# A change to a kernel

A Trainium2 kernel in raw Bass. Each change is traced through the code before it is run; then its result is given, and at the end why.

## The inputs

From the reference program:

~~~python
D_MODEL = 1024
BATCH = 1
SEQ = 1024
DEPTH = 1
N_MIXERS = 3
CHUNK = 64
Q_BLOCK = 128
RMS_EPS = 1e-6
LN_EPS = 1e-5
CONV_WIDTH = D_MODEL
CONV_K = 31
FOX_HEAD_DIM = 64
FOX_HEADS = D_MODEL // FOX_HEAD_DIM
FOX_WIDTH = FOX_HEADS * FOX_HEAD_DIM
SSM_WIDTH = D_MODEL
SSM_GROUP = 16
SSM_GROUPS = SSM_WIDTH // SSM_GROUP
SSM_STATE = 64
DT_MIN = 1e-3
DT_MAX = 1e-1
N_CONV_LAYERS = len(range(0, DEPTH, N_MIXERS))
N_FOX_LAYERS = len(range(1, DEPTH, N_MIXERS))
N_SSM_LAYERS = len(range(2, DEPTH, N_MIXERS))
kernel_name = "interleaved_conv_fox_s5_trunk"
~~~

The reference program's inputs, by name, type and shape:

~~~text
x: float32 [1, 1024, 1024]
norm_g: float32 [1, 1024]
a_w_in: float32 [1, 1024, 3072]
a_conv_w: float32 [1, 31, 1024]
a_conv_b: float32 [1, 1024]
a_ln_g: float32 [1, 1024]
a_ln_b: float32 [1, 1024]
a_w_out: float32 [1, 1024, 1024]
b_w_in: float32 [0, 1024, 4112]
b_f_bias: float32 [0, 16]
b_q_norm: float32 [0, 64]
b_k_norm: float32 [0, 64]
b_w_out: float32 [0, 1024, 1024]
c_w_in: float32 [0, 1024, 2048]
c_log_dt: float32 [0, 64]
c_a_re: float32 [0, 64, 64]
c_a_im: float32 [0, 64, 64]
c_b_re: float32 [0, 64, 64, 16]
c_b_im: float32 [0, 64, 64, 16]
c_c_re: float32 [0, 64, 16, 64]
c_c_im: float32 [0, 64, 16, 64]
c_d: float32 [0, 1024]
c_w_glu: float32 [0, 1024, 1024]
c_b_glu: float32 [0, 1024]
c_w_out: float32 [0, 1024, 1024]
~~~

## The kernel

This version passes the check below. Parts that the changes do not touch are left out, as marked.

~~~python
from contextlib import ExitStack
import concourse.bass as bass
from concourse import mybir
F32 = mybir.dt.float32
F32R = mybir.dt.float32r
ALU = mybir.AluOpType
ACT = mybir.ActivationFunctionType
P = 128
HALF = 512
RMS_EPS = 1e-6
LN_EPS = 1e-5
STAGES = [("ab", 0), ("ab", 1), ("ab", 2), ("ab", 3), ("ab", 4), ("ab", 5), ("ab", 6), ("ab", 7),
          ("g", 0), ("g", 1), ("g", 2), ("g", 3), ("g", 4), ("g", 5), ("g", 6), ("g", 7)]
POOL_TILES = (1, 4)
VECTOR_TILES = (0, 2, 3, 5, 6, 7)
CHAINS = ("odd", "before", "sum")
ROUNDS = [(chain, k) for k in range(1, 16) for chain in CHAINS if (chain, k) != ("before", 15)]
SUM_LAG = 2
LAGGED = [(chain, k - SUM_LAG * (chain == "sum")) for k in range(1, 16 + SUM_LAG) for chain in CHAINS
          if 0 < k - SUM_LAG * (chain == "sum") < 15 + (chain != "before")]
LAGGED.insert(LAGGED.index(("odd", 15)) + 2, ("y_odd", 0))
SHARED_TILE = 7
SHARED = [step for step in LAGGED if step[0] not in ("before", "y_odd")] + [("less", 0), ("y_odd", 0), ("y_even", 0)]
CONV_TRANSPOSES = {(9, 1): [(2, 0), (2, 1)],
                   (11, 1): [(1, 0), (1, 1)],
                   (13, 0): [(3, 0), (3, 1)],
                   (16, 0): [(5, 0), (5, 1)],
                   (18, 1): [(6, 0), (6, 1)],
                   (20, 0): [(4, 0), (4, 1)]}
# ... lines 30 to 38 stand in the diff
            14: (161, 161, 177), 15: (177, 184, 190), 16: (190, 190, 208), 17: (208, 208, 225),
            18: (225, 225, 243), 19: (243, 243, 262), 20: (262, 262, 268), 21: (268, 268, 268),
            22: (268, 268, 268), 23: (268, 268, 268)}
FIRSTS_BY = {2: (0, 3), 3: (0, 3), 4: (3, 3), 5: (3, 3),
             6: (5, 6), 7: (6, 6), 8: (6, 6), 9: (8, 9),
             10: (9, 9), 11: (9, 9), 12: (11, 12), 13: (12, 12),
             14: (12, 12), 15: (12, 15), 16: (15, 15), 17: (15, 15),
             18: (16, 17), 19: (17, 17), 20: (17, 17), 21: (17, 17),
             22: (17, 17), 23: (17, 17)}
FIRST_AFTER = (0, 0, 0, 14, 14, 16, 35, 36, 38, 52, 53, 55, 74, 75, 77, 93, 94)
PRODUCTS_BY = {2: (0, 0), 3: (0, 0), 4: (0, 7), 5: (10, 14),
               6: (16, 20), 7: (24, 27), 8: (30, 33), 9: (37, 41),
               10: (43, 47), 11: (47, 47), 12: (53, 56), 13: (60, 64),
               14: (67, 70), 15: (73, 77), 16: (79, 84), 17: (87, 91),
               18: (94, 96), 19: (100, 104), 20: (108, 109), 21: (109, 109),
               22: (109, 109), 23: (109, 109)}
W_LO_AT = {5: 0, 6: 0, 7: 4, 8: 11, 9: 17, 10: 24, 11: 30, 12: 38, 13: 44, 14: 47,
           15: 53, 16: 61, 17: 67, 18: 74, 19: 81, 20: 88, 21: 95, 22: 103, 23: 108}
BOTH_AT = ((0, 5), (0, 6), (11, 9), (24, 11), (38, 12), (47, 15), (61, 17), (74, 19))
HALF_ORDER = {0: (1, 0), 1: (1, 0), 4: (1, 0), 5: (1, 0)}
RAW_ORDER = ((0, 1), (0, 0), (1, 0))
ROW_ORDER = (4, 5, 6, 7, 0, 1, 2, 3)
ROWS_BEFORE = {2: (4,), 3: (5,), 4: (6,), 5: (7,)}
DIAGS_BEFORE = {5: (4, 5, 6), 6: (7,)}
SPREAD_AT = {1: (0, 4), 0: (3, 0, 3)}
CK = 4
V_SOURCE = ((0, 0), (4, 0), (0, 0), (4, 1), (4, 1), (0, 1), (4, 0))
V_SLOT = ((0, 0), (4, 0), (0, 1), (4, 1), (0, 0), (4, 0), (0, 1))
V_SUM = {2: 0, 5: 1, 4: 2, 6: 3}
W_OPS = [("lo", 0, 0), ("lo", 0, 1), ("lo", 1, 0), ("lo", 1, 1),
         ("22-12", 2, 0), ("22-12", 2, 1), ("lo", 2, 0), ("lo", 2, 1), ("+11", 4, 0), ("+11", 4, 1),
         ("21-", 3, 0), ("21-", 3, 1), ("lo", 3, 0), ("lo", 3, 1), ("lo", 4, 0), ("lo", 4, 1),
# ... lines 71 to 77 stand in the diff
         for part in (("22", "12") if (b, q) == (5, 3) else ADDS[b])]
POST = {post: n + 1 for n, post in enumerate(POSTS)}
EARLIER_ADD = {(b, part, q): max([i for i in range(b) if (i, part, min(q, 3)) in POST], default=None)
               for b, part, q in POSTS}
FIRST_PIECES = ((0, 0), (1, 0), (0, 1), (1, 1))
PIECES_BEFORE = {0: (0,), 1: (1,), 4: (2,), 5: (3,)}
FIRST_TERMS = ((0, 0, 0), (0, 0, 2), (1, 0, 0), (0, 0, 1), (1, 0, 1), (0, 1, 0), (1, 1, 0), (1, 0, 2),
               (0, 1, 2), (1, 1, 2), (0, 1, 1), (1, 1, 1))
WARM_UPS = 10
def gated_conv_layer(nc, x, x_t, w_in, w_out, per_channel, identity, out):
    T, D = x.shape
    NT, KC = T // P, D // P
    HT = (per_channel.shape[1] // KC - 4) // 2
    PAD = HT - 1
    NH = T // HALF
    TPH = HALF // P
    UNITS = [m for kind, j in STAGES for m in ([("b", j), ("a", j)] if kind == "ab" else [("g", j)])]
    NU = len(UNITS)
    PART = {"a": 0, "b": 1, "g": 2}
    Q = HALF // 2
    STEPS = [(j, *step) for j in VECTOR_TILES
             for step in (SHARED if j == SHARED_TILE else [*LAGGED, ("less", 0), ("y_even", 0)])]
    STEP = {step: n + 1 for n, step in enumerate(STEPS)}
    STEP_END = {j: STEP[j, "y_even", 0] for j in VECTOR_TILES}
# ... lines 102 to 115 left out
    with ctx:
        def sb(name, shape, dt=F32, into=ctx):
            return into.enter_context(nc.sbuf_tensor(name, shape, dt))
        def sem(name):
            return ctx.enter_context(nc.semaphore(name))
        nat = sb("nat", [P, NT, D])
# ... lines 122 to 153 left out
        for slot in (3, 0, 1, 2):
            if slot == 0:
                sb("wb_gap", [P, 2 * KC * P])
            wb[slot] = [sb(f"wb_{part}{slot}", [P, CK, HALF], F32R) for part in ("hi", "lo")]
# ... lines 158 to 163 left out
        xt_in = [[sem(f"xt_in{h}{k}") for k in range(KC)] for h in range(NH)]
# ... lines 165 to 169 left out
        diag_ready = [sem(f"diag_ready{h}") for h in range(NH)]
# ... lines 171 to 197 left out
        sums_done = sem("sums_done")
        ct_ready = sem("ct_ready")
        ct_copied = sem("ct_copied")
        stats_ready = sem("stats_ready")
        mv_ready = sem("mv_ready")
        veps_ready = sem("veps_ready")
        rstd_ready = sem("rstd_ready")
        mean_spread = sem("mean_spread")
        rstd_spread = sem("rstd_spread")
        rstd_copied = sem("rstd_copied")
        y_centred = sem("y_centred")
        z_dve = sem("z_dve")
        z_pool = sem("z_pool")
        actv_ready = sem("actv_ready")
        v_ready = sem("v_ready")
        vhi_ready = sem("vhi_ready")
        vlo_ready = sem("vlo_ready")
        wo_in = [[sem(f"wo_in{which}{i}") for i in range(2)] for which in "ab"]
        wb_hi = sem("wb_hi")
        wb_done = sem("wb_done")
        vsum_ready = sem("vsum_ready")
        product_ready = sem("product_ready")
        post_done = sem("post_done")
        y_out = sem("y_out")
        def half_order(m):
            return HALF_ORDER.get(m, (0, 1))
        PASSES = [(0, 1), (1, 1), (0, 0), (1, 0), (2, 0), (3, 0), (2, 1), (3, 1)]
        PASSES += [(m, h) for m in range(4, NU) for h in half_order(m)]
        JOBS = []
        for m, h in PASSES:
            JOBS += [("unit", m, h)]
            JOBS += MID_TRANSPOSES.get((m, h), [])
            JOBS += [("conv", *jh) for jh in CONV_TRANSPOSES.get((m, h), [])]
        TURN = {job: n % 4 for n, job in enumerate(JOBS)}
        LATE = [("unit", m, h) for m, h in PASSES if m >= NU - 2]
        for n, job in enumerate(LATE):
            TURN[job] = TURN[LATE[n % 2]]
        GATED = [("gated", k, h) for h in range(NH) for k in range(KC)]
        FREE = [bank for bank in range(4) if bank not in (TURN[LATE[0]], TURN[LATE[1]])]
        for n, job in enumerate(GATED):
# ... lines 238 to 245 left out
        DVE_SCALES = [(k, h) for h in range(NH) for k in range(KC) if k not in POOL_SCALES[h]]
        Z_COUNT = {(k, h): sum(len(POOL_SCALES[i]) for i in range(h)) + POOL_SCALES[h].index(k) + 1
                   for h in range(NH) for k in POOL_SCALES[h]}
# ... lines 249 to 264 left out
        def w_source(b, i):
            return w_raw("a" if b in W_IN_A else "b", i)
        def w_pair(b, i):
            return [part[:, 2 * i:2 * i + 2, :].rearrange("p k n -> p (k n)") for part in wb[b % 4]]
# ... lines 269 to 290 left out
        def vsum_count(b, k):
            return CK * V_SUM[b] + k + 1
        def out_part(part, t, cols=slice(0, HALF)):
            row, n = TPH * (part[0] == "2") + t, int(part[1]) - 1
# ... lines 295 to 297 left out
        def release(job):
            what, n, h = job
            if what == "unit":
# ... lines 301 to 307 left out
                return g_read, NH * j + h + 1
# ... lines 309 to 314 left out
        def arrival(j, h):
            return NH * j + 1 + half_order(UNITS.index(("a", j))).index(h)
# ... lines 317 to 322 left out
        def first_columns(part):
            return slice(part * KC * P // 2, (part + 1) * KC * P // 2)
        def first_ks(part):
            return slice(part * KC // 2, (part + 1) * KC // 2)
# ... lines 327 to 353 left out
        def _(sp):
            def load_rows(t):
                sp.dma_start(sgate[:, t, :], x[t * P:(t + 1) * P, :]).then_inc(x_sq_in[t], 16)
            def load_columns(h, k):
                sp.dma_start(nat[:, k, half(h)], x_t[h, k]).then_inc(xt_in[h][k], 16)
            def load_weights(m):
                kind, j = UNITS[m]
                sp.dma_start(raw[:, m % 2, :], w_in[PART[kind], j]).then_inc(raw_in[m % 2], 16)
            def load_first_weights(i):
                m, part = FIRST_PIECES[i]
                kind, j = UNITS[m]
                cols = first_columns(part)
                sp.dma_start(raw[:, m, cols], w_in[PART[kind], j, :, cols]).then_inc(w_first_in[i], 16)
# ... lines 367 to 370 left out
            sp.dma_start(ident[:], identity).then_inc(ident_in, 16)
            for k in range(KC):
# ... lines 373 to 375 left out
                if k == 5:
                    sp.wait_ge(w_first_lo, 3)
                    load_weights(2)
            for t in range(TPH):
                load_rows(t)
                if t == 2:
                    sp.wait_ge(w_first_lo, 4)
                    load_weights(3)
            for m in range(4, NU):
                if m == 5:
                    sp.wait_ge(w3lo_ready, 1)
                else:
                    sp.wait_ge(wlo_ready, max(m - 4, 1))
                load_weights(m)
            def load_w_out(which, i, n, kp):
                sp.dma_start(w_raw(which, i).rearrange("p (k n) -> p k n", k=2),
                             w_out[n, 2 * kp + i]).then_inc(wo_in["ab".index(which)][i], 16)
            def load_x(h):
                for t in range(TPH * h, TPH * (h + 1)):
                    sp.wait_ge(actv_ready, KC + t + 1)
                    sp.dma_start(nat[:, t, :], x[t * P:(t + 1) * P, :]).then_inc(x_in[t], 16)
            def store(part, t, cols=slice(0, HALF)):
                row, n = TPH * (part[0] == "2") + t, int(part[1]) - 1
                sp.dma_start(out[row * P:(row + 1) * P, n * HALF + cols.start:n * HALF + cols.stop],
                             out_part(part, t, cols)).then_inc(y_out, 16)
            sp.wait_ge(wlo_ready, NU - 4)
            load_w_out("b", 0, 0, 0)
            sp.wait_ge(wlo_ready, NU - 3)
            load_w_out("a", 0, 0, 1)
            sp.wait_ge(steps_done, len(STEPS))
            sp.wait_ge(sums_done, len(SUMS))
            load_w_out("b", 1, 0, 0)
            load_w_out("a", 1, 0, 1)
            for i in range(2):
                sp.wait_ge(wb_done, W_OP["lo", 0, i])
                load_w_out("b", i, 1, 0)
            for i in range(2):
                sp.wait_ge(wb_done, W_OP["lo", 1, i])
                load_w_out("a", i, 1, 1)
            for i in range(2):
                sp.wait_ge(wb_done, W_OP["22-12", 2, i])
                load_w_out("b", i, 0, 0)
            load_x(0)
            for i in range(2):
                sp.wait_ge(wb_done, W_OP["+11", 4, i])
                load_w_out("b", i, 0, 1)
            load_x(1)
            for i in range(2):
                sp.wait_ge(wb_done, W_OP["lo", 3, i])
                load_w_out("b", i, 1, 0)
            for i in range(2):
                sp.wait_ge(wb_done, W_OP["lo", 4, i])
                load_w_out("a", i, 0, 0)
            for q in range(TPH):
                sp.wait_ge(post_done, POST[1, "11", q])
                store("11", q)
            for i in range(2):
                sp.wait_ge(wb_done, W_OP["12-11", 5, i])
                load_w_out("a", i, 1, 1)
            for q in range(TPH):
                sp.wait_ge(post_done, POST[4, "21", q])
                store("21", q)
            for q in range(TPH):
                sp.wait_ge(post_done, POST[5, "22", q])
                store("22", q)
            for q in range(TPH + 1):
                sp.wait_ge(post_done, POST[6, "12", q])
                store("12", min(q, TPH - 1), piece_columns(6, q))
            sp.wait_ge(y_out, 16 * (NH * NT + 1))
        @block.tensor
        def _(pe):
            def spread_rms(h):
                for i in range(TPH):
                    pe.wait_ge(diag_ready[h], i + 1)
                    ins = nc.tensor.matmul(rms_spread(h)[:, i * P:(i + 1) * P], ones[:], diag(h, i), start=True, stop=True)
# ... lines 451 to 485 left out
            def project(m, h):
# ... lines 487 to 491 left out
                for k in range(KC):
# ... lines 493 to 498 left out
                    if (m, h, k) in MEAN_SPREAD_AT:
                        spread_mean(MEAN_SPREAD_AT[m, h, k])
                    if (m, h, k) in RSTD_SPREAD_AT:
                        spread_rstd(RSTD_SPREAD_AT[m, h, k])
# ... lines 503 to 519 left out
                                           start=True, stop=True)
                ins.then_inc(mean_spread, 1)
            def spread_rstd(h):
                pe.wait_ge(rstd_ready, h + 1)
                for i in range(TPH):
                    t = TPH * h + i
                    ins = nc.tensor.matmul(norm_spread(h, 1)[:, i * P:(i + 1) * P],
                                           rstd[:, t:t + 1].to_broadcast([P, P]), ident[:], start=True, stop=True)
                ins.then_inc(rstd_spread, 1)
            def product_terms(b, q, k):
                k0, h = V_SLOT[b]
                rows = slice(h * HALF + min(q, TPH - 1) * P, h * HALF + (min(q, TPH - 1) + 1) * P)
                for i, (v, w) in enumerate(terms(x_hi, x_lo, *wb[b % 4])):
                    ins = nc.tensor.matmul(product_bank(b, q), v[:, k0 + k, rows], w[:, k, piece_columns(b, q)],
                                           start=(k == 0 and i == 0 and continued(b, q) is None),
                                           stop=(k == CK - 1 and i == 2),
                                           skip_group_check=continued(b, q) is not None)
                if k == CK - 1:
                    ins.then_inc(product_ready, 1)
            def wait_operands(b, k):
                pe.wait_ge(vlo_ready, CK * b + k + 1)
                pe.wait_ge(wb_done, W_OP["lo", b, k // 2])
            def read_norm(h, what):
                if what == 0:
                    pe.wait_ge(y_centred, KC * (h + 1))
                else:
                    pe.wait_ge(z_dve, Z_COUNT[max(kh for kh in DVE_SCALES if kh[1] == h)])
                    pe.wait_ge(rstd_copied, h + 1)
            def out_product(b):
                for q in range(TPH + (b == 6)):
                    if b == 0 and q < 2 or b == 1 and q < 2:
                        read_norm(b, q)
                    elif b == 0:
                        pe.wait_ge(*release(LAST[LEFT[q - 2]]))
                    elif b == 1:
                        pe.wait_ge(post_done, POST[1, "11", q - 2])
                    elif b == 2 and q < 2:
                        pe.wait_ge(*release(LAST[FREE[q]]))
                    elif b == 6 and q >= TPH - 1:
                        pe.wait_ge(post_done, POST[4, ADDS[4][-1], q - TPH + 1])
                    else:
                        earlier = {2: 1, 3: 2, 4: 0, 5: 3, 6: 5}[b]
                        pe.wait_ge(post_done, POST[earlier, ADDS[earlier][-1], q])
                    for k in range(CK):
# ... lines 564 to 578 left out
        def _(act):
# ... lines 580 to 584 left out
            def split_raw(h, k):
                act.wait_ge(xt_in[h][k], 16)
                nc.scalar.activation(x_hi[:, k, half(h)], nat[:, k, half(h)], ACT.Copy,
                                     scale=norm_g[:, k:k + 1]).then_inc(xhi_raw, 1)
            def split_first(i):
                m, part = FIRST_PIECES[i]
                act.wait_ge(w_first_in[i], 16)
                nc.scalar.activation(w_hi[:, m, first_ks(part), :].rearrange("p k n -> p (k n)"),
                                     raw[:, m, first_columns(part)], ACT.Copy).then_inc(w_first_hi, 1)
            def rms_diagonal(t):
                act.wait_ge(ident_in, 16)
                act.wait_ge(rms_ready, rms_count(t))
                nc.scalar.activation(diag(t // TPH, t % TPH), ident[:], ACT.Copy,
                                     scale=rms[:, t:t + 1]).then_inc(diag_ready[t // TPH], 1)
            def copy_rms(h):
                act.wait_ge(rms_all_ready, NH - h)
# ... lines 601 to 615 left out
            def count_used(m):
                kind, _ = UNITS[m]
                act.wait_ge(unit_ready[kind], NH * nth(kind, m))
            def read_unit(m, h):
                kind, j = UNITS[m]
                act.wait_ge(unit_ready[kind], arrival(j, h) if kind == "b" else NH * (nth(kind, m) - 1) + h + 1)
# ... lines 622 to 628 left out
            def first_tap(n):
                j, chain = FIRSTS[n]
                act.wait_ge(u_ready, NH * (j + 1))
# ... lines 632 to 634 left out
                if 2 <= use < 4:
                    act.wait_ge(hn_ready, NH * KC)
# ... lines 637 to 639 left out
                nc.scalar.activation(chain_bank(j, chain), chain_in(j, chain, 0), ACT.Identity,
                                     scale=tap(j, chain, 0), bias=bias(j, chain)).then_inc(firsts_ready, 1)
            def product(n):
                j, chain, k = PRODUCTS[n]
                if k == 0:
                    act.wait_ge(u_ready, NH * (j + 1))
# ... lines 646 to 655 left out
                nc.scalar.activation(dst, chain_in(j, chain, k), ACT.Identity, scale=tap(j, chain, k),
# ... lines 657 to 665 left out
            def split_w_out(b, i):
# ... lines 667 to 670 left out
                else:
                    act.wait_ge(wb_done, W_OP[{2: "22-12", 3: "21-", 4: "+11", 5: "12-11"}[b], b, i])
                if b == 3:
                    count_used(NU - 1)
                if b > 3:
                    act.wait_ge(product_ready, product_count(b - 4, TPH - 1))
                nc.scalar.activation(w_pair(b, i)[0], w_source(b, i), ACT.Copy).then_inc(wb_hi, 1)
            def copy_rstd(h):
                act.wait_ge(rstd_spread, h + 1)
                nc.scalar.activation(rstd_row(h), norm_spread(h, 1), ACT.Copy).then_inc(rstd_copied, 1)
            def act_norm(k, h):
                act.wait_ge(z_pool if k in POOL_SCALES[h] else z_dve, Z_COUNT[k, h])
                wait_bank(act, ("gated", k, h))
                nc.scalar.activation(by_parity(bank(("gated", k, h))), y_half(k, h), ACT.Silu, scale=ln_g[:, k:k + 1],
                                     bias=ln_b[:, k:k + 1]).then_inc(actv_ready, 1)
            def split_v(b, k):
                if b in V_SUM:
                    act.wait_ge(vsum_ready, vsum_count(b, k))
                else:
                    k0, h = V_SOURCE[b]
                    act.wait_ge(v_ready, KC * h + k0 + k + 1)
                if b in (2, 3):
                    count_used(NU - 1)
                if b > 3:
                    act.wait_ge(product_ready, product_count(b - 4, TPH - 1))
                nc.scalar.activation(v_pair(b, k)[0], v_raw(b, k), ACT.Copy).then_inc(vhi_ready, 1)
# ... lines 697 to 742 left out
            read_unit(2, 1)
            act.wait_ge(taps_ready, 2)
            made, begun = 0, 2
            for m in range(2, NU):
                if 2 < m < NU - 2:
                    split_w(m + 2)
                for i, h in enumerate(half_order(m)):
                    while made < PRODUCTS_BY[m][i] or begun < FIRSTS_BY[m][i]:
                        if begun < FIRSTS_BY[m][i] and (made == PRODUCTS_BY[m][i] or FIRST_AFTER[begun] <= made):
                            first_tap(begun)
                            begun += 1
                        else:
                            product(made)
                            made += 1
                    if (m, h) == (NU - 3, 1):
                        act.wait_ge(steps_done, len(STEPS))
                        act.wait_ge(sums_done, len(SUMS))
# ... lines 760 to 779 stand in the diff
                    if m == NU - 3 and h == 1:
                        split_w_out(0, 1)
                        for i in range(2):
                            split_w_out(1, i)
# ... lines 784 to 794 stand in the diff
                split_v(2, k)
            act_norm(6, 1)
            act_norm(7, 1)
            for k in range(CK):
                split_v(3, k)
            for i in range(2):
                split_w_out(3, i)
            for i in range(2):
                split_w_out(4, i)
            for k in range(CK):
                split_v(4, k)
            for b in (5, 6):
                for k in range(CK):
                    split_v(b, k)
                for i in range(2):
                    split_w_out(b, i)
        @block.vector
        def _(dve):
            nc.vector.memset(ones[:], 1.0).then_inc(ones_ready, 1)
# ... lines 814 to 822 left out
            def make_hn(h, k):
                if k == 0:
                    dve.wait_ge(rms_copied, NH - h)
# ... lines 826 to 828 left out
            def split_raw(h, k):
                dve.wait_ge(xhi_raw, col_order(h, k) + 1)
                nc.vector.scalar_tensor_tensor(x_lo[:, k, half(h)], nat[:, k, half(h)], norm_g[:, k:k + 1],
                                               x_hi[:, k, half(h)].bitcast(F32), ALU.mult,
                                               ALU.subtract).then_inc(xlo_raw, 1)
            def split_first(i):
                m, part = FIRST_PIECES[i]
                dve.wait_ge(w_first_hi, i + 1)
                nc.vector.tensor_tensor(w_lo[:, m, first_ks(part), :].rearrange("p k n -> p (k n)"),
                                        raw[:, m, first_columns(part)],
                                        w_hi[:, m, first_ks(part), :].rearrange("p k n -> p (k n)").bitcast(F32),
                                        ALU.subtract).then_inc(w_first_lo, 1)
            def finish_w_lo():
                dve.wait_ge(whi_ready, 2)
                nc.vector.tensor_tensor(w_lo[:, 0, :, :].rearrange("p k n -> p (k n)"), raw[:, 1, :],
                                        w_hi[:, 0, :, :].rearrange("p k n -> p (k n)").bitcast(F32),
                                        ALU.subtract).then_inc(w3lo_ready, 1)
            def scale_gate(j, h):
                dve.wait_ge(unit_ready["b"], arrival(j, h))
                dve.wait_ge(rms_copied, NH - h)
# ... lines 849 to 871 left out
            def step(n):
                j, chain, k = STEPS[n]
                if chain == "less":
                    dve.wait_ge(steps_done, STEP[j, "sum", HT - 1])
                    ins = nc.vector.tensor_tensor(y_part(j, 0), chain_bank(j, "sum"), odd_sum[:], ALU.subtract)
                elif chain == "y_odd":
                    dve.wait_ge(steps_done, STEP[j, "odd", HT - 1])
                    before = chain_bank(j, "before")
                    if j == VECTOR_TILES[0]:
                        dve.wait_ge(xlo_pool, NH * KC)
# ... lines 882 to 885 left out
                elif chain == "y_even":
                    dve.wait_ge(steps_done, STEP[j, "less", 0])
                    before = pool_sum("before") if j == SHARED_TILE else chain_bank(j, "before")
                    ins = nc.vector.tensor_tensor(y_part(j, 0)[:, 1:HALF], y_part(j, 0)[:, 1:HALF],
                                                  before[:, 0:HALF - 1], ALU.subtract)
# ... lines 891 to 894 left out
                        dve.wait_ge(steps_done, STEP[j, chain, k - 1])
                    dst = chain_bank(j, chain)
                    if (chain, k) == ("odd", HT - 1):
                        dst = odd_sum[:]
                    ins = nc.vector.scalar_tensor_tensor(dst, chain_in(j, chain, k), tap(j, chain, k),
                                                         chain_bank(j, chain), ALU.mult, ALU.add)
                ins.then_inc(steps_done, 1)
            def take_stats(g, tiles=range(NT)):
                dve.wait_ge(ct_copied, max(CT[j, tiles[-1] // TPH] for j in CONV_ORDER[2 * g:2 * g + 2]))
                for t in tiles:
                    nc.vector.bn_stats(stats[:, t, g, :], rows[:, t, :]).then_inc(stats_ready, 1)
            def moments(h):
                dve.wait_ge(stats_ready, NT * (KC // 2 - 1) + TPH * (h + 1))
                for t in range(TPH * h, TPH * (h + 1)):
                    nc.vector.bn_aggr(mean_var[:, t, :],
                                      stats[:, t, :, :].rearrange("p g s -> p (g s)")).then_inc(mv_ready, 1)
            def centre(k, h):
                dve.wait_ge(mean_spread, h + 1)
                nc.vector.tensor_tensor(y_half(k, h), y_half(k, h), by_parity(norm_spread(h, 0)),
                                        ALU.subtract).then_inc(y_centred, 1)
            def scale(k, h):
                if k in POOL_SCALES[h]:
                    return
                dve.wait_ge(rstd_copied, h + 1)
                dve.wait_ge(y_centred, KC * h + k + 1)
                nc.vector.tensor_tensor(y_half(k, h), y_half(k, h), by_parity(norm_spread(h, 1)),
                                        ALU.mult).then_inc(z_dve, 1)
            def gate(k, h):
                n = KC * h + k
                dve.wait_ge(actv_ready, n + 1)
                dve.wait_ge(g_read, NH * k + h + 1)
                nc.vector.tensor_tensor(sgate[:, k, half(h)], bank(("gated", k, h)), sgate[:, k, half(h)],
                                        ALU.mult).then_inc(v_ready, 1)
            def split_v(b, k):
                dve.wait_ge(vhi_ready, CK * b + k + 1)
                hi, lo = v_pair(b, k)
                nc.vector.tensor_tensor(lo, v_raw(b, k), hi.bitcast(F32), ALU.subtract).then_inc(vlo_ready, 1)
            def sum_v(b, k):
                if b == 2:
                    dve.wait_ge(v_ready, KC + k + 1)
                    dve.wait_ge(vlo_ready, k + 1)
                    operands = v_raw(0, k), v_raw(5, k), ALU.subtract
                elif b == 5:
                    dve.wait_ge(v_ready, KC + CK + k + 1)
                    dve.wait_ge(vsum_ready, vsum_count(2, k))
                    operands = v_raw(5, k), v_raw(3, k), ALU.add
                elif b == 4:
                    dve.wait_ge(vlo_ready, 3 * CK + k + 1)
                    dve.wait_ge(vsum_ready, vsum_count(5, k))
                    operands = v_raw(3, k), v_raw(2, k), ALU.subtract
                else:
                    dve.wait_ge(vsum_ready, vsum_count(4, k))
                    dve.wait_ge(vlo_ready, CK + k + 1)
                    operands = v_raw(1, k), v_raw(4, k), ALU.subtract
                nc.vector.tensor_tensor(v_raw(b, k), *operands).then_inc(vsum_ready, 1)
            def post(b, part, q):
                dve.wait_ge(product_ready, product_count(b, q))
                tile = min(q, TPH - 1)
                earlier = EARLIER_ADD[b, part, q]
                if earlier is None:
                    dve.wait_ge(x_in[TPH * (part[0] == "2") + tile], 16)
                else:
                    dve.wait_ge(post_done, POST[earlier, part, tile])
                total = out_part(part, tile, piece_columns(b, q))
                nc.vector.tensor_tensor(total, product_bank(b, q), total, ALU.add).then_inc(post_done, 1)
            def posts(b, columns=range(TPH + 1)):
                for post_b, part, q in POSTS:
                    if post_b == b and q in columns:
                        post(b, part, q)
            split_first(0)
            dve.wait_ge(chan_in, 16)
            for k in range(KC):
                if k > 0:
                    for i in PIECES_BEFORE.get(k, ()):
                        split_first(i)
                split_raw(1, k)
            nc.vector.tensor_tensor(w_sum[:], w_even, w_odd, ALU.add).then_inc(taps_ready, 1)
            nc.vector.tensor_tensor(bias_twice[:], conv_b, conv_b, ALU.add).then_inc(taps_ready, 1)
            for k in range(KC):
                for t in DIAGS_BEFORE.get(k, ()):
                    rms_diagonal(t)
                split_raw(0, k)
            scale_gate(0, 1)
# ... lines 978 to 997 left out
            for m in range(2, NU):
                while done < STEPS_BY[m][0]:
                    step(done)
                    done += 1
                if m > 2 and UNITS[m - 1][0] == "a":
                    conv_in(m - 1, half_order(m - 1)[1])
                while done < STEPS_BY[m][1]:
                    step(done)
                    done += 1
                if UNITS[m][0] == "a" and m > 3:
                    conv_in(m, half_order(m)[0])
                while done < STEPS_BY[m][2]:
                    step(done)
                    done += 1
                for g in STATS_AT.get(m, []):
                    take_stats(g)
            assert done == len(STEPS)
# ... lines 1015 to 1054 stand in the diff
            for k in range(CK):
                split_v(4, k)
            posts(2, (3,))
            for k in range(CK):
                split_v(5, k)
                sum_v(6, k)
            for k in range(CK):
                split_v(6, k)
            for b in range(3, 7):
                posts(b)
        @block.gpsimd
        def _(pool):
            def inverse_deviation(h):
                part = slice(TPH * h, TPH * (h + 1))
                pool.wait_ge(mv_ready, TPH * (h + 1))
                nc.gpsimd.tensor_scalar(var_eps[:, part], mean_var[:, part, 1], 1.0, LN_EPS, ALU.mult,
                                        ALU.add).then_inc(veps_ready, 1)
                pool.wait_ge(veps_ready, h + 1)
                nc.gpsimd.tensor_tensor(rstd[:, part], var_eps[:, part], half_neg[:, part],
                                        ALU.pow).then_inc(rstd_ready, 1)
            def inverse_rms(tiles):
                part = slice(tiles[0], tiles[-1] + 1)
                done = rms_count(tiles[0])
                pool.wait_ge(sumsq_ready, ROW_ORDER.index(tiles[-1]) + 1)
                nc.gpsimd.tensor_scalar(mean_sq[:, part], mean_sq[:, part], 1.0 / D, RMS_EPS, ALU.mult,
                                        ALU.add).then_inc(ms_ready, 1)
                pool.wait_ge(ms_ready, done)
                nc.gpsimd.tensor_tensor(rms[:, part], mean_sq[:, part], half_neg[:, part],
                                        ALU.pow).then_inc(rms_ready, 1)
            def finish_x_lo(h, k):
                pool.wait_ge(xhi_ready, col_order(h, k) + 1)
                nc.gpsimd.tensor_tensor(x_lo[:, k, half(h)], nat[:, k, half(h)], x_hi[:, k, half(h)].bitcast(F32),
                                        ALU.subtract).then_inc(xlo_pool, 1)
            def finish_w_lo(m):
                pool.wait_ge(whi_ready, m - 1)
                nc.gpsimd.tensor_tensor(w_lo[:, m % 3, :, :].rearrange("p k n -> p (k n)"), raw[:, m % 2, :],
                                        w_hi[:, m % 3, :, :].rearrange("p k n -> p (k n)").bitcast(F32),
                                        ALU.subtract).then_inc(wlo_ready, 1)
            def scale(k, h):
                pool.wait_ge(rstd_copied, h + 1)
                pool.wait_ge(y_centred, KC * h + k + 1)
                nc.gpsimd.tensor_tensor(y_half(k, h), y_half(k, h), by_parity(rstd_row(h)), ALU.mult).then_inc(z_pool, 1)
            def w_out_op(what, b, i):
                source = w_source(b, i)
                if what == "lo":
                    pool.wait_ge(wb_hi, 2 * b + i + 1)
                    hi, lo = w_pair(b, i)
                    ins = nc.gpsimd.tensor_tensor(lo, source, hi.bitcast(F32), ALU.subtract)
                elif what == "22-12":
                    pool.wait_ge(wo_in[0][i], 32)
                    pool.wait_ge(wo_in[1][i], 32)
                    ins = nc.gpsimd.tensor_tensor(source, source, w_raw("b", i), ALU.subtract)
                elif what == "+11":
                    pool.wait_ge(wo_in[1][i], 48)
                    pool.wait_ge(wb_done, W_OP["lo", 2, i])
                    ins = nc.gpsimd.tensor_tensor(source, source, w_raw("b", i), ALU.add)
                elif what == "21-":
                    pool.wait_ge(wo_in[1][i], 64)
                    pool.wait_ge(wb_done, W_OP["+11", 4, i])
                    ins = nc.gpsimd.tensor_tensor(source, source, w_raw("a", i), ALU.subtract)
                else:
                    pool.wait_ge(wo_in[1][i], 80)
                    pool.wait_ge(wo_in[0][i], 48)
                    ins = nc.gpsimd.tensor_tensor(source, source, w_raw("a", i), ALU.subtract)
                ins.then_inc(wb_done, 1)
            def add_lanes(j):
                pool.wait_ge(u_ready, NH * (j + 1))
                nc.gpsimd.tensor_tensor(u[:, j % 4, 2, PAD:], u[:, j % 4, 0, PAD:], u[:, j % 4, 1, PAD:],
                                        ALU.add).then_inc(both_ready, 1)
            def add_up(n):
                j, chain, k = SUMS[n]
                if chain == "less":
                    pool.wait_ge(sums_done, SUM[j, "sum", HT - 1])
                    ins = nc.gpsimd.tensor_tensor(pconv[:, 0, :], pconv[:, 0, :], pconv[:, 1, :], ALU.subtract)
# ... lines 1129 to 1131 left out
                elif chain == "y_even":
                    ins = nc.gpsimd.tensor_tensor(y_part(j, 0), pconv[:, 0, :], pool_before[:, 0:HALF], ALU.subtract)
# ... lines 1134 to 1154 left out
            finish_w_lo(4)
            for k in range(KC):
                finish_x_lo(0, k)
            due, summed = 5, 1
            for n in range(len(SUMS) + 1):
                while due < NU and n >= W_LO_AT[due] or summed < KC and (n, due) >= BOTH_AT[summed]:
                    if summed < KC and (n, due) >= BOTH_AT[summed]:
                        add_lanes(summed)
                        summed += 1
                    else:
                        finish_w_lo(due)
                        due += 1
                if n == len(SUMS):
                    break
                add_up(n)
            assert (due, summed) == (NU, KC)
            w_out_op(*W_OPS[0])
# ... lines 1172 to 1181 stand in the diff
                w_out_op(*op)
def kernel(**inputs):
    import numpy as np
    import concourse.bacc as bacc
    from concourse.bass_utils import run_bass_kernel_spmd
    def arr(name):
        return np.asarray(inputs[name])
    x = arr("x")[0]
    T, D = x.shape
    KC = D // P
    x = x.reshape(T // HALF, HALF // 2, 2, D).transpose(0, 2, 1, 3).reshape(T, D)
    x_t = x.T.reshape(KC, P, T // HALF, HALF).transpose(2, 0, 1, 3)
    w_in, w_out = arr("a_w_in")[0], arr("a_w_out")[0]
    conv_w = arr("a_conv_w")[0]
    w_in = w_in.reshape(KC, P, 3, KC, P).transpose(2, 3, 1, 0, 4).reshape(3, KC, P, KC * P)
    w_out = w_out.reshape(KC // 2, 2, P, D // HALF, HALF).transpose(3, 0, 2, 1, 4)
    def by_channel(v):
# ... lines 1199 to 1215 left out
~~~

## The check

Each version is built for the chip and then run in the instruction-level simulator with its race detector on. The run must end, and the outputs must be finite and agree with the reference within bounds. A version can fail by a data race, a semaphore race, a deadlock, NaN or inf, wrong values, a read of memory that it has not written, or a refusal by the build. The simulator fills memory that was never written with NaN and refuses most reads of bytes that still belong to an earlier tile. The race detector takes semaphore waits and drains, with what follows from them, as order. Queue order serves between TensorE's matmuls and transposes, except in the row-tile case below; on another engine it does not order a compute instruction's write after an earlier compute instruction's read, whatever the distance. It also counts as data races, when nothing orders them, two engines on one PSUM bank and 32-partition quadrant, reads included; two matmuls from different row tiles of one tiling mode into one bank and quadrant; and two Pool instructions in which different Q7 cores both read or both write the same 16 partitions, the cores being counted from each operand's start partition. A wait on an engine's compute instruction covers its earlier compute instructions. Most reads of SBUF or PSUM bytes last written under another tensor's name are refused, padding included.

## Change 1, to the kernel above

~~~diff
--- before.py
+++ after.py
@@ -30,9 +30,9 @@
 MID_TRANSPOSES = {(6, 1): [("conv", 0, 0), ("conv", 0, 1)],
                   (21, 1): [("conv", 7, 0), ("conv", 7, 1)]}
 STATS_AT = {10: [0], 14: [1], 19: [2]}
-MEAN_SPREAD_AT = {(22, 0, 4): 0, (22, 0, 7): 1}
-RSTD_SPREAD_AT = {(22, 1, 0): 0, (22, 1, 2): 1}
-POOL_SCALES = {0: (0, 2, 4, 6), 1: (0, 2, 4, 6)}
+MEAN_SPREAD_AT = {(22, 0, 3): 0, (22, 0, 7): 1}
+RSTD_SPREAD_AT = {(22, 0, 7): 0, (22, 1, 2): 1}
+POOL_SCALES = {0: (1, 3, 5, 7), 1: (1, 3)}
 STEPS_BY = {2: (0, 0, 0), 3: (0, 0, 12), 4: (12, 12, 29), 5: (29, 35, 41),
             6: (41, 41, 59), 7: (59, 65, 71), 8: (71, 71, 87), 9: (87, 94, 100),
             10: (100, 100, 118), 11: (118, 124, 130), 12: (130, 130, 148), 13: (148, 154, 161),
@@ -71,7 +71,7 @@
          ("12-11", 5, 0), ("12-11", 5, 1), ("lo", 5, 0), ("lo", 5, 1), ("lo", 6, 0), ("lo", 6, 1)]
 W_OP = {op: n + 1 for n, op in enumerate(W_OPS)}
 W_IN_A = (1, 2, 4, 6)
-W_PAUSES = {("lo", 2, 0): 2 * CK, ("21-", 3, 0): 4 * CK, ("12-11", 5, 0): 5 * CK, ("lo", 6, 0): 7 * CK}
+W_PAUSES = {("22-12", 2, 0): CK, ("22-12", 2, 1): 2 * CK, ("lo", 2, 0): 3 * CK, ("21-", 3, 0): 4 * CK, ("12-11", 5, 0): 5 * CK, ("lo", 6, 0): 7 * CK}
 CONTINUES = {3: 2, 4: 0, 6: 5}
 ADDS = (("11",), ("11",), ("22",), ("21",), ("21", "12", "22"), ("22",), ("12",))
 POSTS = [(b, part, q) for b in range(7) for q in range(4 + (b == 6))
@@ -760,20 +760,19 @@
                         split_w_out(0, 0)
                     for _, j, of in MID_TRANSPOSES.get((m, h), ()):
                         copy_conv(j, of)
+                    if (m, h) == (NU - 2, 0):
+                        copy_rstd(0)
                     if (m, h) == (NU - 2, 1):
-                        copy_rstd(0)
+                        copy_rstd(1)
                         act_norm(0, 0)
-                        copy_rstd(1)
                         act_norm(1, 0)
                     if (m, h) == (NU - 1, 0):
                         for k in range(2, 6):
                             act_norm(k, 0)
                     if (m, h) == (NU - 1, 1):
-                        split_v(0, 0)
-                        split_v(0, 1)
+                        for k in range(CK):
+                            split_v(0, k)
                         act_norm(6, 0)
-                        split_v(0, 2)
-                        split_v(0, 3)
                         act_norm(7, 0)
                     if UNITS[m][0] != "a" and m > 2:
                         read_unit(m, h)
@@ -784,11 +783,12 @@
                     for jh in CONV_TRANSPOSES.get((m, h), []):
                         copy_conv(*jh)
             assert made == len(PRODUCTS) and begun == len(FIRSTS)
-            for k in range(CK):
+            for k in range(2):
                 act_norm(k, 1)
+            for k in range(CK):
                 split_v(1, k)
-            act_norm(4, 1)
-            act_norm(5, 1)
+            for k in range(2, KC - 2):
+                act_norm(k, 1)
             for i in range(2):
                 split_w_out(2, i)
             for k in range(CK):
@@ -1015,40 +1015,48 @@
             for h in range(NH):
                 take_stats(KC // 2 - 1, range(TPH * h, TPH * (h + 1)))
                 moments(h)
-            for k in range(CK):
+            for k in range(KC):
                 centre(k, 0)
+            for k in range(KC):
                 scale(k, 0)
             gate(0, 0)
-            for k in range(CK, KC):
-                centre(k, 0)
-                scale(k, 0)
-                if k % 2:
-                    gate(k // 2 - 1, 0)
+            gate(1, 0)
+            for k in range(CK):
+                centre(k, 1)
+            gate(2, 0)
             gate(3, 0)
             for k in range(CK):
-                centre(k, 1)
                 scale(k, 1)
-                gate(CK + k, 0)
-                split_v(0, k)
             for k in range(CK, KC):
                 centre(k, 1)
+            for k in range(CK):
+                split_v(0, k)
+            for k in range(CK):
+                gate(CK + k, 0)
+            for k in range(CK, KC):
                 scale(k, 1)
             for k in range(CK):
+                split_v(1, k)
+            for k in range(CK):
                 gate(k, 1)
-                split_v(1, k)
             for k in range(CK):
                 sum_v(2, k)
             for k in range(CK):
                 split_v(2, k)
-            posts(0)
-            posts(1, (0,))
             for k in range(CK, KC):
                 gate(k, 1)
+            posts(0, (0,))
+            posts(1, (0,))
+            posts(0, (1,))
             posts(1, (1,))
             for k in range(CK):
+                split_v(3, k)
+            posts(0, (2,))
+            posts(1, (2,))
+            posts(0, (3,))
+            posts(1, (3,))
+            for k in range(CK):
                 sum_v(5, k)
-                split_v(3, k)
-            posts(1, (2, 3))
             posts(2, (0, 1, 2))
             for k in range(CK):
                 sum_v(4, k)
@@ -1172,10 +1180,12 @@
             for h in range(NH):
                 inverse_deviation(h)
             w_out_op(*W_OPS[1])
-            for h in range(NH):
-                for k in POOL_SCALES[h]:
-                    scale(k, h)
-                w_out_op(*W_OPS[2 + h])
+            for k in POOL_SCALES[0]:
+                scale(k, 0)
+            w_out_op(*W_OPS[2])
+            w_out_op(*W_OPS[3])
+            for k in POOL_SCALES[1]:
+                scale(k, 1)
             for op in W_OPS[4:]:
                 if op in W_PAUSES:
                     pool.wait_ge(vlo_ready, W_PAUSES[op])
~~~

### Trace

1. The diff, in order.
 - Constants: `MEAN_SPREAD_AT` (22,0,4) to (22,0,3); `RSTD_SPREAD_AT` (22,1,0) to (22,0,7); `POOL_SCALES` to odd tiles, four for h=0 and two for h=1. These touch the norm_spread banks, z_dve and z_pool.
 - `W_PAUSES`: vlo_ready pauses of 4, 8 and 12 before the ops of block 2.
 - ACT loop: `copy_rstd(0)` at (22,0), `copy_rstd(1)` ahead of `act_norm(0, 0)`, all of `split_v(0, k)` ahead of `act_norm(6, 0)`.
 - ACT tail: two act_norm, four `split_v(1, k)`, then act_norm 2 to 5.
 - DVE tail: centre, scale, gate, split_v and posts are reordered; posts 0 and 1 are interleaved; `sum_v(5, k)` moves behind them.
 - Pool: the h=0 scales, two "lo" ops, then the h=1 scales.

2. Spreads. Does the earlier `spread_rstd(0)` stall PE? It does `pe.wait_ge(rstd_ready, h + 1)`, value 1, which Pool raises from `inverse_deviation(0)`, needing mv_ready 4 from `moments(0)`. None of that needs unit 22. At (22,0,7) PE runs `spread_mean(1)` then `spread_rstd(0)`, as the two ifs stand. ACT then meets `copy_rstd(0)` (rstd_spread 1) at (22,0) and `copy_rstd(1)` (rstd_spread 2, issued at (22,1,2)) at (22,1). The counts agree. Inside `spread_mean` the lines are left out.

3. Scale counts. `Z_COUNT` for Pool gives h=0: 1, 3, 5, 7 to 1..4, and h=1: 1, 3 to 5, 6. Pool issues exactly that order. DVE skips those tiles, scaling 0, 2, 4, 6 for h=0, then 0, 2, then 4, 5, 6, 7 for h=1: ten z_dve increments in `DVE_SCALES` order; the line that numbers the DVE entries is left out. `read_norm` takes the largest DVE tile, (6,0) and (7,1), each the last scale of its half. y_centred still rises in the order `KC * h + k + 1`. This closes.

4. Can ACT and DVE block each other? Take gated tiles rotating over two banks as the tight case; `wait_bank` is left out.
 - DVE gates (0..3, 0) need act_norm 0 to 3, issued by (23,0). `split_v(0, k)` on DVE needs vhi 1..4; ACT issues those at (23,1) with v_ready 1..4 already met.
 - `act_norm(6, 0)` would need gate(4,0), which DVE issues after `split_v(0, 3)`; ACT has already issued its side. gate(7,0) needs g_read 15, from unit (23,0).
 - `split_v(1, k)` on ACT needs v_ready 5..8, the gates (4..7, 0). DVE reaches its `split_v(1, k)` after `scale(7, 1)`, before gate(0,1); ACT issues its side after only `act_norm(1, 1)`. That act_norm needs Pool's `scale(1, 1)`, behind `("lo", 1, 0/1)`, whose wb_hi 3 and 4 come from unit 21.
 - `split_w_out(2, 1)` needs "22-12", paused on vlo_ready 8, already produced. `split_v(2, k)` needs vsum 1..4 from `sum_v(2, k)`; the ACT steps behind it, act_norm 0 to 3 and `split_v(1, k)` among them, are issued earlier on ACT. Pool's pause of 12 needs `split_v(2, 3)`, which precedes gate(4,1).
 No cycle appears.

5. Sums. `sum_v(5, k)` writes v_raw(5), source (0,1), reading v_raw(3), source (4,1). It waits v_ready 13..16 and vsum 1..4. `split_v(3, k)` only reads (4,1), and `sum_v(4, k)` still waits `3 * CK + k + 1`, 13..16. vsum order stays 2, 5, 4, 6, and vlo order stays 0, 1, 2, 3, 4. This closes.

6. Posts. The numbering is untouched: `POSTS = [(b, part, q) for b in range(7) for q in range(4 + (b == 6))`, with `POST = {post: n + 1 ...}`. With `ADDS` of ("11",) for b = 0 and 1, POST of (0,"11",0..3) is 1..4 and of (1,"11",0..3) is 5..8. The new DVE issue order is (0,0), (1,0), (0,1), (1,1), (0,2), (1,2), (0,3), (1,3). The actual counts after each are therefore 1..8 in that order, so (0,1) raises 3, not 2; (0,2) raises 5, not 3; (0,3) raises 7, not 4.

7. Does `post(1, "11", q)` still wait for `post(0, "11", q)`? `EARLIER_ADD[1, "11", q]` is 0, so the wait is `dve.wait_ge(post_done, POST[earlier, part, tile])`, value q+1.
 - q=0: waits 1, raised by (0,0). Ordered.
 - q=1: waits 2, raised by (1,0). The add of (0,1) raises 3, so it is not covered.
 - q=2: waits 3, raised by (0,1); the add of (0,2) raises 5. Not covered.
 - q=3: waits 4, raised by (1,1); the add of (0,3) raises 7. Not covered.
 The instruction is `tensor_tensor(total, product_bank(b, q), total, ALU.add)` with `total = out_part("11", tile, ...)`, the same [128, 512] region for both blocks. So (1,1) reads and rewrites what the immediately preceding DVE instruction writes.

8. Does some other wait give that order? The remaining one is `product_ready` at `product_count(1, 1)`. PE's product (1,1) waits on `read_norm(1, 1)` (z_dve, rstd_copied) and operands (vlo_ready 5..8, wb_done), all earlier than the posts. For q=2 PE waits `POST[1, "11", 0]` = 5, and the fifth increment now is (0,2), so product (1,2) happens to follow add (0,2); `product_ready` carries that order to post (1,2). For q=3 PE waits 6, the increment of (1,2), before (0,3) at 7, so nothing covers that pair. This corrects step 7: q=2 is closed indirectly, q=1 and q=3 are not. Could the engine itself order them? The Trainium skill's VectorE page says the DRAIN between Vector instructions does not make a same-engine read-after-write safe.

9. Remaining users. PE's waits of 5 and 6 do not hang: the fifth post needs product (0,2) and the sixth product (1,2), both issued ahead of their dependents. `store("11", q)` waits 5..8; adds (1,0..3) land at 2, 4, 6, 8, so stores are covered. Block 2's waits of 7 and 8 cover (1,2) and (1,3). From 9 on, numbering matches again.

10. Weighing. The reordered norm, gate and Pool work closes on its counts. The interleaved posts leave `post(1, "11", 1)` waiting for 2 where add (0,1) is the third increment, and likewise (1,3) against (0,3): a read and a write of one SBUF tile by adjacent DVE instructions with no order, on every schedule. In-order execution may still give right sums, but the detector counts the pair. The forecast is a data race.

Verdict before the run: it fails with a data race (chance of passing: 4 in 100).

### Result

The version failed with a data race.

~~~text
RaceCondition: Single-core race (core 0)
READ(nat) without proper synchronization with prior op WRITE(nat) which is DVE instruction #438, but this READ is only synchronized with DVE instructions through #437.
Prior Instruction I-3808 : DVE TensorTensor wait:S[x_in1]>=16 out=[dt.float32@nat_set+1024:[[8192, 128], [1, 512]]] in=[dt.float32@acc_set+512:[[2048, 128], [1, 512]], dt.float32@nat_set+1024:[[8192, 128], [1, 512]]] op=AluOpType.add  update:S[post_done]++1
Current Instruction I-3811 : DVE TensorTensor wait:S[post_done]>=2 out=[dt.float32@nat_set+1024:[[8192, 128], [1, 512]]] in=[dt.float32@acc_set+1536:[[2048, 128], [1, 512]], dt.float32@nat_set+1024:[[8192, 128], [1, 512]]] op=AluOpType.add  update:S[post_done]++1
~~~

## Trying a fix

Step 7 found it: #438 (I-3808) is add (0,"11",1), the third increment; I-3811 is `post(1, "11", 1)`, whose wait of 2 reaches only #437, add (1,"11",0). `POST` must number adds as issued, which also mends q=3 and keeps the interleaving.

~~~diff
--- before.py
+++ after.py
@@ -77,4 +77,5 @@
 POSTS = [(b, part, q) for b in range(7) for q in range(4 + (b == 6))
          for part in (("22", "12") if (b, q) == (5, 3) else ADDS[b])]
+POSTS.sort(key=lambda post: (max(post[0], 1), post[2] if post[0] < 2 else 0))
 POST = {post: n + 1 for n, post in enumerate(POSTS)}
 EARLIER_ADD = {(b, part, q): max([i for i in range(b) if (i, part, min(q, 3)) in POST], default=None)
~~~

The stable sort numbers block 0 as 1, 3, 5, 7 and block 1 as 2, 4, 6, 8, matching the issue order; later blocks keep theirs. Each block 1 add then waits for its block 0 add. PE's waits of 2 and 4 name the adds that free its banks, and stores wait for 2, 4, 6, 8. No cycle appears. The remaining risk is a second fault in the reordered norm work, where bank waits are left out. Chance of passing: 87 in 100.

The patched version passed the check.

The run bears out the numbering as the cause and shows no second fault; it was not run on a chip. The patch cures the fault and keeps the interleaving and all of change 1. That the adds of counts 2 and 4 free PE's banks rests on `product_bank`, and the order of the blocks on PE rests on the calls of `out_product`; both are left out. The same line mends q=3 and block 4's waits on `POST[0, "11", q]`, which block 2's earlier waits on PE had covered.

## Why change 1 failed

Where one engine's instructions all increment one counting semaphore, a wait for a count of it covers one of them only if that instruction's increment is among those that the count must include. A number from `POST` guarantees this when the increments come in the table's order; in another order each wait must be checked, and some still cover their adds, as the waits of `store("11", q)` did. The rule comes from the code's count arithmetic. Before change 1 the whole of `posts(0)` was issued ahead of the first `posts(1, (0,))`, so `POST` agreed with the issue order. The stale cases behind the Trainium skill's DRAIN rule are not this full-width add, so harm on a chip is unclear.

The trace in hindsight. The cause was reached rightly. Steps 6 and 7 decided it, and step 8 rightly takes q=2 back as ordered through PE and leaves q=3 open; the message reports one pair alone. Steps 2, 3 and 4 rested partly on left-out lines (inside `spread_mean`, the line that numbers the DVE entries of `Z_COUNT`, `wait_bank`). The first run did not come to compare the outputs, because the race stopped it. The patched version keeps all that reordering and passes, which bears their conclusions out in the simulator.

To carry over. When instructions that increment one counting semaphore are reordered, list the actual increment order beside the table that numbers them, and recheck every wait taken from that table, including waits of the same engine on its own adds.
